# A change to a kernel

A Trainium2 kernel in raw Bass. Each change is traced through the code before it is run; then its result is given, and at the end why.

## The inputs

From the reference program:

~~~python
D_MODEL = 1024
BATCH = 1
SEQ = 256
DEPTH = 2
CTX_LEN = 256
GRID_W = 64
N_MOD = 6
CONV_DIM = 512
CONV_K = 31
MLA_HEADS = 8
Q_LORA = 384
KV_LORA = 256
QK_NOPE = 64
QK_ROPE = 32
V_HEAD = 64
QK_HEAD = QK_NOPE + QK_ROPE
AXIS_PAIRS = QK_ROPE // 4
ROPE_THETA = 10000.0
SOFTMAX_SCALE = 1.0 / math.sqrt(QK_HEAD)
Q_BLOCK = 128
GMLP_DIM = 512
GMLP_GROUPS = 8
GMLP_GROUP_DIM = GMLP_DIM // GMLP_GROUPS
CHUNK = 128
N_BRANCH = 3
COL_Q = 2 * CONV_DIM
COL_KV = COL_Q + Q_LORA
COL_KR = COL_KV + KV_LORA
COL_GM = COL_KR + QK_ROPE
COL_GATE = COL_GM + 2 * GMLP_DIM
IN_DIM = COL_GATE + N_BRANCH * D_MODEL
D_FF = 2816
N_EXPERTS = 8
TOP_K = 2
D_FF_EXPERT = 3584
MOE_BLOCK = 128
N_DENSE_LAYERS = (DEPTH + 1) // 2
N_MOE_LAYERS = DEPTH // 2
RMS_EPS = 1e-6
LN_EPS = 1e-5
kernel_name = "hybrid_conv_mla_gmlp_moe_dit"
~~~

The reference program's inputs, by name, type and shape:

~~~text
x: float32 [1, 256, 1024]
c: float32 [1, 1024]
ctx: float32 [1, 256, 1024]
c_ctx: float32 [1024]
w_mod: float32 [2, 1024, 6144]
b_mod: float32 [2, 6144]
norm_g: float32 [2, 4, 1024]
w_in: float32 [2, 1024, 5792]
b_gate: float32 [2, 3072]
conv_dw: float32 [2, 31, 512]
conv_db: float32 [2, 512]
conv_ln_g: float32 [2, 512]
conv_ln_b: float32 [2, 512]
w_conv_out: float32 [2, 512, 1024]
q_norm_g: float32 [2, 384]
w_uq: float32 [2, 384, 768]
kv_norm_g: float32 [2, 256]
w_ukv: float32 [2, 256, 1024]
w_attn_out: float32 [2, 512, 1024]
gmlp_ln_g: float32 [2, 512]
gmlp_ln_b: float32 [2, 512]
w_spatial: float32 [2, 8, 128, 128]
b_spatial: float32 [2, 8, 128]
w_gmlp_out: float32 [2, 512, 1024]
w_out: float32 [2, 1024, 1024]
ffn_w13: float32 [1, 1024, 5632]
ffn_w2: float32 [1, 2816, 1024]
router_w: float32 [1, 1024, 8]
moe_w13: float32 [1, 8, 1024, 7168]
moe_w2: float32 [1, 8, 3584, 1024]
~~~

## The kernel

This version passes the check below. Parts that the changes do not touch are left out, as marked.

~~~python
from contextlib import ExitStack
import numpy as np
import concourse.bass as bass
from concourse import mybir
F32 = mybir.dt.float32
F32R = mybir.dt.float32r
I32 = mybir.dt.int32
U32 = mybir.dt.uint32
ACT = mybir.ActivationFunctionType
ALU = mybir.AluOpType
AX = mybir.AxisListType
P = 128
D = 1024
KD = D // P
LAT = 256
TOK = 512
LAYERS = 2
HEADS = 8
QK_HEAD = 96
NOPE = 64
VH = 64
# ... lines 22 to 26 left out
FF_TILES = FF // P
FF_GROUPS = (8, 8, 6)
EXPERTS = 8
FFE = 3584
SLOTS = 128
# ... lines 32 to 39 stand in the diff
LN_EPS = 1e-5
PARAMS = (("b_mod", 48), ("norm_g", 32), ("b_gate", 24), ("conv_dw", 4 * TAPS), ("conv_db", 4),
          ("conv_ln_g", 4), ("conv_ln_b", 4), ("q_norm_g", 3), ("kv_norm_g", 2), ("gmlp_ln_g", 4),
          ("gmlp_ln_b", 4))
PCOL = {}
# ... lines 45 to 49 left out
HN = FFE // NB
KQ = HN // P
STEPS = []
for _q in range(1, NB + 1):
    STEPS += [("a", _q, 0), ("turn", _q - 1, 0)]
    if _q == 1:
        STEPS.append(("scatter", 0, 0))
# ... lines 57 to 72 left out
ESPLIT = 6
# ... lines 74 to 76 left out
VECS = 6
MOD_START = 2 * KD
MOD_A = 3
MOD_B = 8
MODS = [(L, g, k) for L in range(LAYERS) for g in range(VECS) for k in range(KD)]
MOD_COL = 256
# ... lines 83 to 102 stand in the diff
        for s in ("gv", "gu"):
            for i in range(4):
                chunks.append((s, L, i))
                accs.append((s, L, i))
        for f in range(8):
            for key, fed in [(("gate", L, f, b), [("gate", L, f, b)]) for b in range(3)] + [
                    (("br", L, f), [("br", L, f, 0), ("br", L, f, 1)]), (("brg", L, f), [("br", L, f, 2)])]:
                chunks.append(key)
                accs += fed
        for f in range(8):
            chunks.append(("out", L, f))
            accs.append(("out", L, f))
        if L == 0:
            k0 = 0
            for g, n in enumerate(FF_GROUPS):
                for k in range(k0, k0 + n):
                    for s in ("fa", "fg"):
# ... lines 120 to 129 left out
CHUNK, ACC, PART = plan()
# ... lines 131 to 137 left out
    def next(self, s, k=1):
        self.n[s] = self.n.get(s, 0) + k
        return self.n[s]
def build(nc, A, out):
    with ExitStack() as ctx:
# ... lines 143 to 155 left out
        rope = place("rope", [P, LAT], F32)
# ... lines 157 to 160 left out
        rstd = place("rstd", [P, TOK], F32)
# ... lines 162 to 181 left out
        ah = place("ah", [P, KD, TOK], F32R)
        al = place("al", [P, KD, TOK], F32R)
# ... lines 184 to 193 left out
        cnh = place("cnh", [P, 5, TOK], F32R)
        cnl = place("cnl", [P, 5, TOK], F32R)
# ... lines 196 to 204 left out
        c32 = place("c32", [P, 5, TOK], F32, w1)
        sq5 = place("sq5", [P, 5, TOK], F32, w1 + 10240)
        csig = place("csig", [P, 2, TOK], F32, w1 + 20480)
        krt = place("krt", [P, 2, TOK], F32, w1 + 24576)
        kT = place("kT", [QK_HEAD, HEADS, TOK], F32, w1)
        V = place("V", [P, 4, HEADS * VH], F32, w1 + 16384)
# ... lines 211 to 277 left out
        before = place("before", [P, 17], F32)
# ... lines 279 to 300 left out
        const_landed = sem("const_landed")
# ... lines 302 to 308 left out
        chunk_used = sem("chunk_used")
        part = sem("part")
# ... lines 311 to 330 left out
        norm_t = sem("norm_t")
        x_hi = sem("x_hi")
        x_lo = sem("x_lo")
        sub_ready = sem("sub_ready")
        sig_ready = sem("sig_ready")
# ... lines 336 to 384 left out
        def p_(L, name, i=0, n=1):
            c = PCOL[name] + i
            return par[L][:, c:c + n]
# ... lines 388 to 411 left out
        def taken(eng, key):
            a = ACC[key]
            eng.wait_ge(acc_free[a % 2], a // 2 + 1)
        n_const = 2
        block = ctx.enter_context(nc.Block())
        @block.sync
        def _(sp):
# ... lines 419 to 433 left out
            for c in range(total):
                for i in range(3):
                    if c == CHUNK[("out", 1, 2 * i + 2)]:
                        sp.wait_ge(chunk_used, CHUNK[("gate", 1, 7, 2)] + 1)
# ... lines 438 to 441 left out
                if c == RAW - 1:
                    sp.dma_start(ident[:], A["ident"]).then_inc(const_landed, 16)
                    sp.dma_start(rope[:], A["rope"]).then_inc(const_landed, 16)
# ... lines 445 to 450 left out
            sp.wait_ge(chunk_used, total)
            sp.dma_start(iota[:], A["iota"]).then_inc(const_landed, 16)
            sp.dma_start(rc[:], A["rc"]).then_inc(const_landed, 16)
            sp.dma_start(rw[:], A["rw"]).then_inc(const_landed, 16)
# ... lines 455 to 474 left out
            for half in range(2):
                sp.wait_ge(fin_ready, KD // 2 * (half + 1))
                ks = slice(KD // 2 * half, KD // 2 * (half + 1))
                sp.dma_start(out[:, ks, :], hres[:, ks, 0:LAT]).then_inc(out_landed, 16)
            sp.wait_ge(out_landed, 32)
        @block.gpsimd
        def _(pool):
# ... lines 482 to 484 left out
            pool.wait_ge(chunk_used, CHUNK[("brg", 0, 7)] + 1)
            for i in range(VECS * KD):
                if i == MOD_B - 1:
                    pool.wait_ge(chunk_used, CHUNK[("out", 0, 0)] + 1)
# ... lines 489 to 491 left out
            pool.wait_ge(chunk_used, len(CHUNK))
# ... lines 493 to 496 left out
        def _(pe):
            n = Counts()
            def mm3(dst, wh, wl, xh, xl, first, last):
                pe.matmul(dst, wh, xh, start=first, stop=False, skip_group_check=True)
                pe.matmul(dst, wh, xl, start=False, stop=False, skip_group_check=True)
                return pe.matmul(dst, wl, xh, start=False, stop=last, skip_group_check=True)
            def weights(key):
                c = CHUNK[key]
                pe.wait_ge(w_lo, c + 1)
                return whi[c % SPLIT], wlo[c % SPLIT]
            def bank(key):
                a = ACC[key]
                if a >= 2:
                    pe.wait_ge(acc_free[a % 2], a // 2)
                return acc_bank[a % 2]
            def column_tile(key, xh, xl, nk, ntok, off=0, acc=None, wait_x=None, signal=chunk_used):
                wh, wl = weights(key)
                b = bank(acc or key)
                for k in range(nk):
                    if wait_x is not None:
                        pe.wait_ge(x_lo, wait_x[k])
                    cols = slice(off + k * P, off + (k + 1) * P)
# ... lines 519 to 532 stand in the diff
                if n.n.get(sumsq_psum):
                    pe.wait_ge(std_ready, n.n[sumsq_psum])
            def add_squares(x, ntok, first, last):
                w = ntok // 4
                for j in range(4):
# ... lines 538 to 540 left out
            def spread_roots(ntok):
                w = ntok // 4
                pe.wait_ge(rs_ready, n.next(rs_ready))
                for j in range(4):
                    mm = pe.matmul(RB[:, j * w:(j + 1) * w], sel8[:, 2 * j:2 * j + 1].broadcast_to([P, P]),
                                   rstd[:, 0:w], start=True, stop=True, skip_group_check=True)
                mm.then_inc(rb_psum, 1)
            def sum_squares(nk, src, ntok, quarters=False):
                stat_bank()
                if quarters:
                    for k in range(nk):
                        pe.wait_ge(sq_ready, n.next(sq_ready))
                        mm = add_squares(src(k), ntok, k == 0, k == nk - 1)
                    mm.then_inc(sumsq_psum, 1)
                    n.next(sumsq_psum)
                    return
                for k in range(nk):
                    pe.wait_ge(sq_ready, n.next(sq_ready))
                    mm = pe.matmul(STAT[:, 0:ntok], ones[:], src(k), start=(k == 0), stop=(k == nk - 1))
                mm.then_inc(sumsq_psum, 1)
                n.next(sumsq_psum)
# ... lines 562 to 590 left out
            xl_seen = 0
            for L in range(LAYERS):
# ... lines 593 to 604 left out
                else:
# ... lines 606 to 614 left out
                            mm.then_inc(sumsq_psum, 1)
                        mod_chunk()
                    n.next(sumsq_psum)
                    spread_roots(TOK)
                    turn_rows(2 * VECS - 2)
# ... lines 620 to 637 stand in the diff
                    for k in range(2):
# ... lines 639 to 654 stand in the diff
                    for hh_ in range(2):
                        b = bank(("uq", L, j, hh_))
                        for k in range(3):
                            cols = slice((k * 2 + hh_) * P, (k * 2 + hh_ + 1) * P)
                            mm = mm3(b[:, 0:nq], wh[:, cols], wl[:, cols], cnh[:, 2 + k, 0:nq],
                                     cnl[:, 2 + k, 0:nq], k == 0, k == 2)
                        mm.then_inc(chunk_used if hh_ else part, 1)
# ... lines 662 to 668 stand in the diff
                        pe.wait_ge(exp_ready, base_u + u - 1)
                    lo, hi = keys_of(t)
                    pe.matmul(sc_bank[u % 2][:, 0:hi - lo], qT_of(j)[:, h, t * P:(t + 1) * P],
                              kT[:, 2 * j + h, lo:hi], start=True, stop=True).then_inc(sc_ready, 1)
                def turn(u):
# ... lines 674 to 676 left out
                        pe.wait_ge(pt_ready, base_u + u)
                    for i in range((hi - lo) // P):
                        mm = pe.transpose(TB[:, i * P:(i + 1) * P], pr[:, u % 2, i * P:(i + 1) * P], ident[:])
                    mm.then_inc(pt_psum, 1)
                def values(u):
# ... lines 682 to 687 stand in the diff
                    for i in range(nk):
                        mm = pe.matmul(o_bank[u % 2][:, 0:VH], pT[:, u % 2, i * P:(i + 1) * P],
                                       V[:, lo // P + i, (2 * j + h) * VH:(2 * j + h + 1) * VH],
                                       start=(i == 0), stop=(i == nk - 1))
                    mm.then_inc(o_psum, 1)
                def outputs(j):
                    pe.wait_ge(o_ready, base_u + (j + 1) * pair_units(L))
                    b = bank(("ot", L, j))
                    for t in range(nq // P):
# ... lines 697 to 708 stand in the diff
                        turn(s - 2)
                    if output_pair(L, s) is not None:
                        outputs(output_pair(L, s))
                    if 3 <= s <= len(units) + 2:
                        values(s - 3)
                    if s and query_pair(L, s) is not None:
                        queries(query_pair(L, s))
# ... lines 716 to 719 left out
                for i in range(4):
                    column_tile(("gv", L, i), ah, al, KD, nq)
                for i in range(4):
                    column_tile(("gu", L, i), ah, al, KD, nq)
# ... lines 724 to 758 left out
                for f in range(8):
# ... lines 760 to 763 left out
                    if f == 0:
                        pe.wait_ge(x_lo, xl_seen)
# ... lines 766 to 768 left out
                xw = [xl_seen + k + 1 for k in range(KD)]
                xl_seen += KD
                for f in range(8):
                    column_tile(("out", L, f), mh, ml, KD, nq, wait_x=xw if f == 0 else None)
# ... lines 773 to 796 left out
                else:
                    spread_roots(nq)
                    sum_squares(KD, lambda k: t16[:, k, 0:nq], nq, quarters=True)
                    spread_roots(nq)
                if L == 0:
                    xw = [xl_seen + k + 1 for k in range(KD)]
                    xl_seen += KD
                    k0 = 0
# ... lines 805 to 811 stand in the diff
                            if k < 2 * KD:
                                mod_chunk()
                            if k in (KD + 2, 2 * KD + 2):
                                turn_rows(VECS + 1 + k // KD)
                        xw2 = [xl_seen + i + 1 for i in range(ng)]
                        xl_seen += ng
                        for f in range(8):
                            column_tile(("f2", g, f), hh, hl, ng, TOK, wait_x=xw2 if f == 0 else None)
# ... lines 820 to 828 left out
            pe.wait_ge(const_landed, 16 * (n_const + 3))
# ... lines 830 to 864 left out
            def product13(which, it, c, count):
                if count is not None:
                    pe.wait_ge((silu_done, h_done)[which], count)
                for k in range(KD):
                    if k % 4 == 0:
                        pe.wait_ge(e_lo, it * EN + (c + k // 4 + 1))
                    wh, wl = ehi[(c + k // 4) % ESPLIT], elo[(c + k // 4) % ESPLIT]
                    cols = slice(k % 4 * HN, (k % 4 + 1) * HN)
# ... lines 873 to 889 left out
            def scatter(it, last):
                pe.wait_ge(y_lo, it * 2 + 1)
                for m in (3,) if last else range(3):
# ... lines 893 to 896 left out
                    cols = slice(half * 512, half * 512 + 512)
# ... lines 898 to 900 left out
            def iteration(it, steps):
                c = EPRE
                for kind, q, half in steps:
# ... lines 904 to 916 left out
                    elif kind == "w2":
# ... lines 918 to 922 left out
                        wh, wl = ehi[c % ESPLIT], elo[c % ESPLIT]
                        for k in range(KQ):
                            cols = slice(k * 512, (k + 1) * 512)
# ... lines 926 to 948 left out
        def _(act):
            n = Counts()
            hi_done = [0]
            def round_to(c_last):
                while hi_done[0] <= min(c_last, len(CHUNK) - 1):
                    c = hi_done[0]
                    act.wait_ge(raw_landed[c % RAW], 16 * (c // RAW + 1))
                    if c >= SPLIT:
                        act.wait_ge(chunk_used, c - SPLIT + 1)
                    nc.scalar.copy(whi[c % SPLIT][:], raw[c % RAW][:]).then_inc(w_hi, 1)
                    hi_done[0] += 1
            def chain(ins):
                ins.then_inc(act_chain, 1)
                act.wait_ge(act_chain, n.next(act_chain))
            def await_acc(key, chunk=None):
                round_to(CHUNK[chunk or key] + 2)
                act.wait_ge(chunk_used, CHUNK[chunk or key] + 1)
                return acc_bank[ACC[key] % 2], acc_free[ACC[key] % 2]
            def await_part(key, chunk):
                round_to(CHUNK[chunk] + 1)
                act.wait_ge(part, PART[key] + 1)
                return acc_bank[ACC[key] % 2], acc_free[ACC[key] % 2]
# ... lines 971 to 975 left out
            def root(ntok, inv_n, which):
                act.wait_ge(sumsq_psum, n.next(sumsq_psum))
                nc.scalar.activation(std[:, 0:ntok], STAT[:, 0:ntok], ACT.Sqrt, bias=eps[:, which:which + 1],
                                     scale=inv_n).then_inc(std_ready, 1)
            def affine_hi(which, ntok, dst, chunks_at=()):
                for k in range(KD):
                    if k in chunks_at:
                        round_to(hi_done[0])
                    for lo, hi, s in streams(ntok):
                        act.wait_ge(norm_t, n.next(norm_t))
# ... lines 986 to 992 left out
            def round_e(it, c):
# ... lines 994 to 996 left out
                nc.scalar.copy(ehi[c % ESPLIT][:], eraw[c % ERAW][:]).then_inc(e_hi, 1)
            def copy_rows(v):
# ... lines 999 to 1001 left out
                nc.scalar.copy(modrow[v % 2][:], mod_bank(v)).then_inc(mod_rows, 1)
# ... lines 1003 to 1005 left out
            for L in range(LAYERS):
                nq = live(L)
                if L == 0:
# ... lines 1009 to 1014 left out
                    round_to(0)
                    affine_hi(0, TOK, ah, (1, 6))
                else:
                    pre_squares(True)
                    root_quarters(TOK)
                    copy_rows(2 * VECS - 2)
                    copy_rows(2 * VECS - 1)
                    affine_hi(0, TOK, ah)
                def low_rank(t, name, ntok):
                    b, free = await_acc((name, L))
# ... lines 1025 to 1030 stand in the diff
                nc.scalar.copy(krt[64:96, 0, LAT:TOK], b[64:96, LAT:TOK]).then_inc(sig_ready, 1)
                for t in range(3):
                    low_rank(2 + t, f"q{t}", nq)
                def low_norm(tiles, ntok, g_name):
# ... lines 1035 to 1065 stand in the diff
                    act.wait_ge(const_landed, 16 * n_const)
                def take_queries(j):
                    for hh_ in range(2):
                        key = ("uq", L, j, hh_)
                        b, free = (await_acc if hh_ else await_part)(key, ("uq", L, j))
# ... lines 1071 to 1081 stand in the diff
                        act.wait_ge(pt_psum, base_u + u + 1)
                        if base_u + u >= 2:
                            act.wait_ge(o_psum, base_u + u - 1)
                        nc.scalar.copy(pT[:, u % 2, 0:hi - lo], TB[:, 0:hi - lo]).then_inc(pt_ready, 1)
                    if s < len(units):
# ... lines 1087 to 1103 left out
                    if out_j is not None:
                        b = acc_bank[ACC[("ot", L, out_j)] % 2]
                        nc.scalar.copy(oh[:, out_j, 0:nq], b[:, 0:nq]).then_inc(x_hi, 1)
                    if s and query_pair(L, s) is not None:
                        take_queries(query_pair(L, s))
                for i in range(4):
                    b, free = await_acc(("gv", L, i))
                    nc.scalar.activation(vT[:, i, 0:nq], b[:, 0:nq], ACT.Gelu_apprx_tanh).then_inc(free, 1)
                for i in range(4):
                    b, free = await_acc(("gu", L, i))
                    nc.scalar.activation(uT[:, i, 0:nq], b[:, 0:nq], ACT.Gelu_apprx_tanh).then_inc(free, 1)
# ... lines 1115 to 1120 left out
                    if i == 2:
                        for k in range(4):
                            act.wait_ge(norm_t, n.next(norm_t))
                            nc.scalar.activation(vT[:, k, 0:nq], vT[:, k, 0:nq], ACT.Identity,
                                                 bias=p_(L, "gmlp_ln_b", k),
                                                 scale=p_(L, "gmlp_ln_g", k)).then_inc(vt_ready, 1)
                round_to(CHUNK[("gu", L, 3)] + 2)
                for c in range(nq // P):
                    act.wait_ge(vt_psum, n.next(vt_psum))
                    nc.scalar.copy(vtok[:, c, :], TB[:]).then_inc(vtok_ready, 1)
# ... lines 1131 to 1133 left out
                for i in range(4):
                    act.wait_ge(sp_done, 4 * L + i + 1)
                    nc.scalar.copy(gmh[:, i, 0:nq], uT[:, i, 0:nq]).then_inc(x_hi, 1)
                for f in range(8):
                    for b_ in range(3):
                        b, free = await_acc(("gate", L, f, b_))
                        nc.scalar.activation(gsig[:, b_, 0:nq], b[:, 0:nq], ACT.Sigmoid,
                                             bias=p_(L, "b_gate", 8 * b_ + f)).then_inc(free, 1)
                        if (f, b_) == (0, 0):
                            root(nq, 1.0 / CONV, 1)
                        if (f, b_) == (0, 1):
                            for i in range(4):
                                act.wait_ge(norm_t, n.next(norm_t))
                                nc.scalar.activation(vT[:, i, 0:nq], cacc[:, i, 0:nq], ACT.Silu,
                                                     bias=p_(L, "conv_ln_b", i),
                                                     scale=p_(L, "conv_ln_g", i)).then_inc(vt_ready, 1)
                                act.wait_ge(vt_ready, 8 * L + 4 + i + 1)
                                nc.scalar.copy(uch[:, i, 0:nq], vT[:, i, 0:nq]).then_inc(x_hi, 1)
                    round_to(CHUNK[("brg", L, f)] + 2)
                    act.wait_ge(norm_t, n.next(norm_t))
                    nc.scalar.copy(mh[:, f, 0:nq], msum[:, f % 2, 0:nq]).then_inc(x_hi, 1)
                for f in range(8):
                    b, free = await_acc(("out", L, f))
                    nc.scalar.copy(y16[:, f, 0:nq], b[:, 0:nq]).then_inc(free, 1)
                    act.wait_ge(free, ACC[("out", L, f)] // 2 + 1)
# ... lines 1159 to 1169 left out
                if L == 0:
# ... lines 1171 to 1174 left out
                    for g, ng in enumerate(FF_GROUPS):
                        for i in range(ng):
                            k = k0 + i
                            b, free = await_acc(("fa", k))
                            if k >= 2:
                                taken(act, ("fg", k - 2))
                            nc.scalar.activation(fsil[:, k % 2, :], b[:], ACT.Silu).then_inc(free, 1)
                            round_to(CHUNK[("fg", k)] + 2)
                            taken(act, ("fg", k))
                            nc.scalar.copy(hh[:, i, :], fh[:, k % 2, :]).then_inc(x_hi, 1)
                            if k in (KD, 2 * KD):
                                copy_rows(VECS + 1 + k // KD)
                        for f in range(8):
                            b, free = await_acc(("f2", g, f))
                            if g == 2:
                                act.wait_ge(free, ACC[("f2", g, f)] // 2 + 1)
# ... lines 1191 to 1197 left out
            for k in range(KD):
                act.wait_ge(norm_t, n.next(norm_t))
# ... lines 1200 to 1202 left out
            nc.scalar.copy(lgT[:], MISC[0:8, 0:LAT]).then_inc(lgt_ready, 1)
# ... lines 1204 to 1213 left out
            def copy_slots(k):
                act.wait_ge(st_psum, k)
                nc.scalar.copy(STr[:], MISC[:, 0:2 * P].rearrange("p (t s) -> p t s", t=2)).then_inc(st_ready, 1)
# ... lines 1217 to 1238 left out
            def iteration(it, steps):
                c = EPRE
                for kind, q, half in steps:
                    if (kind, half) == ("scatter", 1):
                        copy_slots(it + 2)
                    elif kind == "turn":
                        act.wait_ge(hT_psum, it * NB + (q + 1))
                        nc.scalar.copy(hTh[:], ps[4][:].rearrange("p (k s) -> p k s", k=KQ)).then_inc(hT_hi, 1)
# ... lines 1247 to 1273 left out
        def _(dve):
# ... lines 1275 to 1277 left out
            def rest_to(c_last):
                while lo_done[0] <= min(c_last, len(CHUNK) - 1):
                    c = lo_done[0]
                    dve.wait_ge(w_hi, c + 1)
                    dve.tensor_tensor(wlo[c % SPLIT][:], raw[c % RAW][:], whi[c % SPLIT][:].bitcast(F32),
                                      ALU.subtract).then_inc(w_lo, 1)
                    lo_done[0] += 1
            def chain(ins):
                ins.then_inc(dve_chain, 1)
                dve.wait_ge(dve_chain, n.next(dve_chain))
            def await_acc(key, chunk=None):
                rest_to(CHUNK[chunk or key] + 2)
                dve.wait_ge(chunk_used, CHUNK[chunk or key] + 1)
                return acc_bank[ACC[key] % 2], acc_free[ACC[key] % 2]
            def await_part(key, chunk):
                rest_to(CHUNK[chunk] + 1)
                dve.wait_ge(part, PART[key] + 1)
                return acc_bank[ACC[key] % 2], acc_free[ACC[key] % 2]
            def invert(ntok):
                dve.wait_ge(std_ready, n.next(std_ready))
                chain(dve.reciprocal(rstd[:, 0:ntok], std[:, 0:ntok]))
            def invert_quarters(ntok):
                dve.wait_ge(std_ready, n.next(std_ready))
                dve.reciprocal(rstd[:, 0:ntok // 4], std[:, 0:ntok // 4]).then_inc(rs_ready, 1)
                dve.wait_ge(rb_psum, n.next(rb_psum))
            def lo_of(dst, x, hi_part):
                dve.wait_ge(x_hi, n.next(x_hi))
                dve.tensor_tensor(dst, x, hi_part.bitcast(F32), ALU.subtract).then_inc(x_lo, 1)
            def modulated(which, ntok, dst_h, dst_l, chunks_at=()):
                sts = streams(ntok)
                for k in range(KD + 1):
                    if k in chunks_at:
                        rest_to(lo_done[0])
                    if k < KD:
                        for lo, hi, s in sts:
                            dve.scalar_tensor_tensor(t16[:, k, lo:hi], hres[:, k, lo:hi],
                                                     modc[:, 2 * which, s, k:k + 1], RB[:, lo:hi],
                                                     ALU.mult, ALU.mult).then_inc(norm_t, 1)
                    if k and dst_l is not None:
                        for i, (lo, hi, s) in enumerate(sts):
# ... lines 1318 to 1322 left out
                            if i == len(sts) - 1:
                                ins.then_inc(x_lo, 1)
# ... lines 1325 to 1334 left out
            def taps(count):
                for _ in range(count):
                    if not taps_left:
                        return
                    L, i, t = min(taps_left[:2], key=lambda x: (x[2], x[1]))
                    taps_left.remove([L, i, t])
                    if t + 1 < TAPS:
                        taps_left.insert(0, [L, i, t + 1])
                    ns = live(L) // LAT
                    src = up[:, i, 0:ns, t:t + LAT]
                    acc = cacc[:, i, 0:ns * LAT].rearrange("p (s t) -> p s t", s=ns)
                    w = p_(L, "conv_dw", TAPS * i + t)
                    if t == 0:
                        ins = dve.tensor_scalar(acc, src, w, p_(L, "conv_db", i), ALU.mult, ALU.add)
                    else:
                        dve.wait_ge(tap_done[i], (TAPS - 1) * L + t)
                        ins = dve.scalar_tensor_tensor(acc, src, w, acc, ALU.mult, ALU.add)
                    ins.then_inc(tap_done[i] if t < TAPS - 1 else conv_sum, 1)
            def modulation(L, lo, hi):
                dve.wait_ge(modcol_done, VECS * L + hi // 8)
                cols = column_bank(VECS * L + lo // 8)[:, MOD_COL:MOD_COL + 96].rearrange("p (m s) -> p s m", s=2)
# ... lines 1356 to 1360 left out
                for s in range(2):
                    for w in range(2):
                        scale, gate = slice(24 * w + 8, 24 * w + 16), slice(24 * w + 16, 24 * w + 24)
                        if lo <= scale.start < hi:
                            chain(dve.scalar_tensor_tensor(modc[:, 2 * w, s, :], modT[:, s, scale], 1.0,
                                                           p_(L, "norm_g", 16 * w, 8), ALU.add, ALU.mult))
                        if lo <= gate.start < hi:
                            chain(dve.tensor_tensor(modc[:, 2 * w + 1, s, :], modT[:, s, gate],
                                                    p_(L, "norm_g", 16 * w + 8, 8), ALU.mult))
# ... lines 1370 to 1372 left out
            for L in range(LAYERS):
# ... lines 1374 to 1377 left out
                    modulation(0, 0, 16)
                    dve.wait_ge(xt_landed, 16)
                modulated(0, TOK, ah, al, (1, 2, 8) if L == 0 else ())
                if L:
# ... lines 1382 to 1409 stand in the diff
                    dve.tensor_tensor(up[:, i, 0:ns, PAD:PAD + LAT],
                                      b[:, 0:nq].rearrange("p (s t) -> p s t", s=ns),
                                      csig[:, i % 2, 0:nq].rearrange("p (s t) -> p s t", s=ns),
# ... lines 1413 to 1425 stand in the diff
                    for hh_ in range(2):
                        key = ("uq", L, j, hh_)
                        b, free = (await_acc if hh_ else await_part)(key, ("uq", L, j))
                        dve.wait_ge(sig_ready, n.next(sig_ready))
                        chain(dve.tensor_tensor(rstd[64:96, 0:LAT], b[96:128, 0:LAT], rope[96:128, :], ALU.mult))
                        chain(dve.tensor_tensor(rstd[64:96, LAT:TOK], b[64:96, 0:LAT], rope[64:96, :], ALU.mult))
# ... lines 1432 to 1440 stand in the diff
                        dve.wait_ge(sc_ready, base_u + s + 1)
                        chain(dve.tensor_reduce(rowmax[:, i:i + 1], sc_bank[i][:, 0:hi - lo], AX.X, ALU.max))
                        dve.tensor_scalar(negmax[:, i:i + 1], rowmax[:, i:i + 1], -SCALE, None,
                                          ALU.mult).then_inc(negmax_ready, 1)
# ... lines 1445 to 1450 left out
                    taps(TAPS_UNIT[L])
# ... lines 1452 to 1464 left out
                def centre(x):
                    chain(dve.tensor_scalar(rstd[:, 0:nq], STAT[:, 0:nq], 1.0 / CONV, None, ALU.mult))
                    for i in range(4):
                        dve.tensor_tensor(x[:, i, 0:nq], x[:, i, 0:nq], rstd[:, 0:nq], ALU.subtract).then_inc(sub_ready, 1)
# ... lines 1469 to 1476 left out
                for i in range(4):
                    dve.tensor_tensor(vT[:, i, 0:nq], vT[:, i, 0:nq], rstd[:, 0:nq], ALU.mult).then_inc(norm_t, 1)
# ... lines 1479 to 1485 left out
                for i in range(4):
# ... lines 1487 to 1492 left out
                    dve.tensor_tensor(uT[:, i, 0:nq], uT[:, i, 0:nq], msum[:, i % 2, 0:nq], ALU.mult).then_inc(sp_done, 1)
# ... lines 1494 to 1497 left out
                for i in range(4):
                    dve.tensor_tensor(cacc[:, i, 0:nq], cacc[:, i, 0:nq], rstd[:, 0:nq], ALU.mult).then_inc(norm_t, 1)
# ... lines 1500 to 1502 left out
                for f in range(8):
# ... lines 1504 to 1506 left out
                    for b_ in range(3):
                        key = ("br", L, f, b_)
                        b, free = (await_part(key, ("br", L, f)) if b_ == 0 else
                                   await_acc(key, (("br", L, f) if b_ == 1 else ("brg", L, f))))
                        if b_ == 0:
                            for gb in range(3):
                                taken(dve, ("gate", L, f, gb))
                            dve.tensor_tensor(m0, b[:, 0:nq], gsig[:, 0, 0:nq], ALU.mult).then_inc(free, 1)
                        else:
                            dve.tensor_tensor(gsig[:, b_, 0:nq], b[:, 0:nq], gsig[:, b_, 0:nq],
                                              ALU.mult).then_inc(free, 1)
                        dve.wait_ge(free, ACC[key] // 2 + 1)
                    chain(dve.tensor_tensor(m0, m0, gsig[:, 1, 0:nq], ALU.add))
                    dve.tensor_tensor(m0, m0, gsig[:, 2, 0:nq], ALU.add).then_inc(norm_t, 1)
# ... lines 1521 to 1526 left out
                if L == 0:
# ... lines 1528 to 1530 left out
                    for g, ng in enumerate(FF_GROUPS):
                        for i in range(ng):
                            k = k0 + i
                            rest_to(CHUNK[("fa", k)] + 2)
                            b, free = await_acc(("fg", k))
                            taken(dve, ("fa", k))
                            dve.tensor_tensor(fh[:, k % 2, :], b[:], fsil[:, k % 2, :], ALU.mult).then_inc(free, 1)
                            taken(dve, ("fg", k))
                            lo_of(hl[:, i, :], fh[:, k % 2, :], hh[:, i, :])
                        for f in range(8):
                            b, free = await_acc(("f2", g, f))
                            if g == 0:
                                dve.tensor_copy(y16[:, f, :], b[:]).then_inc(free, 1)
                            else:
                                dve.tensor_tensor(y16[:, f, :], b[:], y16[:, f, :], ALU.add).then_inc(free, 1)
# ... lines 1546 to 1551 left out
            dve.wait_ge(const_landed, 16 * (n_const + 3))
# ... lines 1553 to 1562 left out
            def hidden(it, c, q):
                dve.wait_ge(e_used, it * EN + (c + 2))
                dve.wait_ge(silu_done, it * NB + (q + 1))
                dve.tensor_tensor(hq[:], acc_bank[1][:], sact[:], ALU.mult).then_inc(h_done, 1)
# ... lines 1567 to 1580 left out
            dve.tensor_tensor(mask[:], oh1[:], oh2[:], ALU.add).then_inc(mask_ready, 1)
# ... lines 1582 to 1639 left out
            def add_rows(it, last):
                for m in (3,) if last else range(3):
                    t, cols = m % 2, slice(m // 2 * 512, m // 2 * 512 + 512)
# ... lines 1643 to 1648 left out
            def iteration(it, steps):
                c = EPRE
                for kind, q, half in steps:
# ... lines 1652 to 1660 left out
                    elif kind == "w2":
                        rest_next(it, c + ESPLIT, steps)
                        if q == NB - 1:
                            dve.wait_ge(y_hi, it * 2 + (half + 1))
                            cols = slice(half * 512, half * 512 + 512)
# ... lines 1666 to 1692 left out
COL_KR = COL_KV + 256
# ... lines 1694 to 1696 left out
def tiles(w):
# ... lines 1698 to 1702 left out
def dense_chunk(a, key):
    kind, L = key[0], key[1]
# ... lines 1705 to 1708 left out
    if kind == "kr":
        kr = w_in[L, :, COL_KR:COL_KR + 32]
# ... lines 1711 to 1716 left out
        return tiles((w[:, :, :NOPE] if kind == "uk" else w[:, :, NOPE:]).reshape(256, 512))
# ... lines 1718 to 1788 left out
~~~

## The check

Each version is built for the chip and then run in the instruction-level simulator with its race detector on. The run must end, and the outputs must be finite and agree with the reference within bounds. A version can fail by a data race, a semaphore race, a deadlock, NaN or inf, wrong values, a read of memory that it has not written, or a refusal by the build. The simulator fills memory that was never written with NaN and refuses most reads of bytes that still belong to an earlier tile.

## Change 1, to the kernel above

~~~diff
--- before.py
+++ after.py
@@ -32,8 +32,10 @@
 CH = 1024
 RAW = 4
 SPLIT = 3
-TAPS_CA = (5, 5, 5, 5)
-TAPS_UNIT = (2, 3)
+TAPS_IN = {"ca0": (2, 1), "cg1": (4, 2), "ca1": (3, 1), "kv0": (5, 6), "kv1": (5, 6), "kr": (3, 4), "q0": (5, 3),
+           "q1": (5, 3), "q2": (5, 3), "cg2": (3, 2), "ca2": (2, 1), "cg3": (2, 1), "ca3": (3, 1), "uk": (5, 5),
+           "uv": (3, 4)}
+TAPS_UNIT = (1, 3)
 TAPS_GV = 5
 SCALE = QK_HEAD ** -0.5
 RMS_EPS = 1e-6
@@ -83,20 +85,18 @@
 def plan():
     chunks, accs = [], []
     for L in range(LAYERS):
-        for t in ("kv0", "kv1", "kr", "q0", "q1", "q2"):
-            chunks.append((t, L))
-            accs.append((t, L))
-        for i in range(4):
-            for s in ("cg", "ca"):
-                chunks.append((s, L, i))
-                accs.append((s, L, i))
+        for t in (("cg", L, 0), ("ca", L, 0), ("cg", L, 1), ("ca", L, 1), ("kv0", L), ("kv1", L), ("kr", L),
+                  ("q0", L), ("q1", L), ("q2", L), ("cg", L, 2), ("ca", L, 2), ("cg", L, 3), ("ca", L, 3)):
+            chunks.append(t)
+            accs.append(t)
         chunks.append(("uk", L))
         accs += [("uk", L, j) for j in range(4)]
-        chunks.append(("uv", L))
-        accs += [("uv", L, t) for t in range(4)]
         for j in range(4):
             chunks.append(("uq", L, j))
             accs += [("uq", L, j, h) for h in range(2)]
+            if j == 0:
+                chunks.append(("uv", L))
+                accs += [("uv", L, t) for t in range(4)]
             if j > L:
                 accs.append(("ot", L, j - 1 - L))
         accs += [("ot", L, j) for j in range(3 - L, 4)]
@@ -519,14 +519,15 @@
                     mm = mm3(b[:, 0:ntok], wh[:, cols], wl[:, cols], xh[:, k, 0:ntok], xl[:, k, 0:ntok],
                              k == 0, k == nk - 1)
                 mm.then_inc(signal, 1)
-            def column_pair(keys, xh, xl, wait_x):
+            def column_pair(keys, xh, xl, wait_x, ntok):
                 ws = [weights(key) for key in keys]
                 bs = [bank(key) for key in keys]
                 for k in range(KD):
                     pe.wait_ge(x_lo, wait_x[k])
                     cols = slice(k * P, (k + 1) * P)
                     for (wh, wl), b in zip(ws, bs):
-                        mm = mm3(b[:], wh[:, cols], wl[:, cols], xh[:, k, :], xl[:, k, :], k == 0, k == KD - 1)
+                        mm = mm3(b[:, 0:ntok], wh[:, cols], wl[:, cols], xh[:, k, 0:ntok], xl[:, k, 0:ntok],
+                                 k == 0, k == KD - 1)
                         if k == KD - 1:
                             mm.then_inc(chunk_used, 1)
             def stat_bank():
@@ -620,18 +621,21 @@
                     turn_rows(2 * VECS - 1)
                 xw = [xl_seen + k + 1 for k in range(KD)]
                 xl_seen += KD
-                column_pair((("kv0", L), ("kv1", L)), ah, al, xw)
-                column_tile(("kr", L), ah, al, KD, TOK)
+                column_pair((("cg", L, 0), ("ca", L, 0)), ah, al, xw, nq)
+                column_tile(("cg", L, 1), ah, al, KD, nq)
+                column_tile(("ca", L, 1), ah, al, KD, nq)
+                for t in ("kv0", "kv1", "kr"):
+                    column_tile((t, L), ah, al, KD, TOK)
                 for t in ("q0", "q1", "q2"):
                     column_tile((t, L), ah, al, KD, nq)
-                for i in range(4):
-                    column_tile(("cg", L, i), ah, al, KD, nq)
-                    column_tile(("ca", L, i), ah, al, KD, nq)
-                    if i == 0:
-                        sum_squares(2, lambda k: sq5[:, k, :], TOK)
-                    if i == 1:
-                        sum_squares(3, lambda k: sq5[:, 2 + k, 0:nq], nq)
-                pe.wait_ge(x_lo, xl_seen + 2)
+                column_tile(("cg", L, 2), ah, al, KD, nq)
+                sum_squares(2, lambda k: sq5[:, k, :], TOK)
+                column_tile(("ca", L, 2), ah, al, KD, nq)
+                sum_squares(3, lambda k: sq5[:, 2 + k, 0:nq], nq)
+                column_tile(("cg", L, 3), ah, al, KD, nq)
+                column_tile(("ca", L, 3), ah, al, KD, nq)
+                xl_seen += 5
+                pe.wait_ge(x_lo, xl_seen)
                 wh, wl = weights(("uk", L))
                 for j in range(4):
                     b = bank(("uk", L, j))
@@ -639,16 +643,6 @@
                         cols = slice(k * 512 + j * P, k * 512 + (j + 1) * P)
                         mm = mm3(b[:], wh[:, cols], wl[:, cols], cnh[:, k, :], cnl[:, k, :], k == 0, k == 1)
                     mm.then_inc(chunk_used if j == 3 else part, 1)
-                wh, wl = weights(("uv", L))
-                for t in range(4):
-                    b = bank(("uv", L, t))
-                    ts = slice(t * P, (t + 1) * P)
-                    for k in range(2):
-                        mm = mm3(b[:], cnh[:, k, ts], cnl[:, k, ts], wh[:, k * 512:(k + 1) * 512],
-                                 wl[:, k * 512:(k + 1) * 512], k == 0, k == 1)
-                    mm.then_inc(chunk_used if t == 3 else part, 1)
-                xl_seen += 5
-                pe.wait_ge(x_lo, xl_seen)
                 units = UNITS[L]
                 def queries(j):
                     wh, wl = weights(("uq", L, j))
@@ -662,7 +656,7 @@
                 def scores(u):
                     j, h, t = units[u]
                     if (h, t) == (0, 0):
-                        taken(pe, ("uv", L, 3))
+                        taken(pe, ("uk", L, 3))
                         taken(pe, ("uq", L, j, 0))
                         taken(pe, ("uq", L, j, 1))
                     if base_u + u >= 2:
@@ -682,6 +676,8 @@
                     j, h, t = units[u]
                     lo, hi = keys_of(t)
                     nk = (hi - lo) // P
+                    if u == 0:
+                        taken(pe, ("uv", L, 3))
                     pe.wait_ge(pt_ready, base_u + u + 1)
                     if base_u + u >= 2:
                         pe.wait_ge(o_ready, base_u + u - 1)
@@ -697,12 +693,19 @@
                         mm = pe.transpose(b[:, t * P:(t + 1) * P], otok[:, t, :], ident[:])
                     mm.then_inc(ot_psum, 1)
                 base_u = 0 if L == 0 else len(UNITS[0])
+                queries(0)
+                wh, wl = weights(("uv", L))
+                for t in range(4):
+                    b = bank(("uv", L, t))
+                    ts = slice(t * P, (t + 1) * P)
+                    for k in range(2):
+                        mm = mm3(b[:], cnh[:, k, ts], cnl[:, k, ts], wh[:, k * 512:(k + 1) * 512],
+                                 wl[:, k * 512:(k + 1) * 512], k == 0, k == 1)
+                    mm.then_inc(chunk_used if t == 3 else part, 1)
                 stat_bank()
                 if L == 0:
                     pe.wait_ge(const_landed, 16 * n_const)
                 for s in range(len(units) + 4):
-                    if s == 0:
-                        queries(0)
                     if s < len(units):
                         scores(s)
                     if 2 <= s <= len(units) + 1:
@@ -805,7 +808,7 @@
                     for g, ng in enumerate(FF_GROUPS):
                         for k in range(k0, k0 + ng):
                             if k == 0:
-                                column_pair((("fa", 0), ("fg", 0)), ah, al, xw)
+                                column_pair((("fa", 0), ("fg", 0)), ah, al, xw, TOK)
                             else:
                                 column_tile(("fa", k), ah, al, KD, TOK)
                                 column_tile(("fg", k), ah, al, KD, TOK)
@@ -1025,6 +1028,14 @@
                     nc.scalar.copy(c32[:, t, 0:ntok], b[:, 0:ntok]).then_inc(free, 1)
                     act.wait_ge(free, ACC[(name, L)] // 2 + 1)
                     nc.scalar.activation(sq5[:, t, 0:ntok], c32[:, t, 0:ntok], ACT.Square).then_inc(sq_ready, 1)
+                def conv_gate(i):
+                    b, free = await_acc(("cg", L, i))
+                    if i >= 2:
+                        taken(act, ("ca", L, i - 2))
+                    nc.scalar.activation(csig[:, i % 2, 0:nq], b[:, 0:nq], ACT.Sigmoid).then_inc(free, 1)
+                    round_to(CHUNK[("ca", L, i)] + 2)
+                conv_gate(0)
+                conv_gate(1)
                 low_rank(0, "kv0", TOK)
                 low_rank(1, "kv1", TOK)
                 b, free = await_acc(("kr", L))
@@ -1035,31 +1046,21 @@
                     for t in tiles:
                         act.wait_ge(norm_t, n.next(norm_t))
                         nc.scalar.copy(cnh[:, t, 0:ntok], sq5[:, t, 0:ntok]).then_inc(x_hi, 1)
-                for i in range(4):
-                    b, free = await_acc(("cg", L, i))
-                    if i >= 2:
-                        taken(act, ("ca", L, i - 2))
-                    nc.scalar.activation(csig[:, i % 2, 0:nq], b[:, 0:nq], ACT.Sigmoid).then_inc(free, 1)
-                    round_to(CHUNK[("ca", L, i)] + 2)
-                    if i == 1:
-                        root(TOK, 1.0 / 256, 0)
-                        low_norm((0, 1), TOK, "kv_norm_g")
-                    if i == 2:
-                        root(nq, 1.0 / 384, 0)
-                        low_norm((2, 3, 4), nq, "q_norm_g")
+                conv_gate(2)
+                root(TOK, 1.0 / 256, 0)
+                low_norm((0, 1), TOK, "kv_norm_g")
+                root(nq, 1.0 / 384, 0)
+                low_norm((2, 3, 4), nq, "q_norm_g")
+                conv_gate(3)
                 act.wait_ge(x_lo, XLO_0 * L + 13)
-                taken(act, ("ca", L, 3))
+                taken(act, ("kr", L))
+                chain(nc.scalar.copy(kT[64:96, :, :], krt[64:96, 0:1, :].broadcast_to([32, HEADS, TOK])))
+                round_to(CHUNK[("uk", L)] + 1)
                 for j in range(4):
                     key = ("uk", L, j)
                     b, free = await_part(key, ("uk", L)) if j < 3 else await_acc(key, ("uk", L))
                     chain(nc.scalar.copy(kT[0:64, 2 * j, :], b[0:64, :]))
                     nc.scalar.copy(kT[0:64, 2 * j + 1, :], b[64:128, :]).then_inc(free, 1)
-                taken(act, ("kr", L))
-                chain(nc.scalar.copy(kT[64:96, :, :], krt[64:96, 0:1, :].broadcast_to([32, HEADS, TOK])))
-                for t in range(4):
-                    key = ("uv", L, t)
-                    b, free = await_part(key, ("uv", L)) if t < 3 else await_acc(key, ("uv", L))
-                    nc.scalar.copy(V[:, t, :], b[:]).then_inc(free, 1)
                 units = UNITS[L]
                 base_u = 0 if L == 0 else len(UNITS[0])
                 if L == 0:
@@ -1071,11 +1072,15 @@
                         if nq == TOK:
                             nc.scalar.copy(qT_of(j)[64:96, hh_, LAT:TOK], b[64:96, LAT:TOK])
                         nc.scalar.copy(qT_of(j)[0:64, hh_, 0:nq], b[0:64, 0:nq]).then_inc(sig_ready, 1)
+                taken(act, ("ca", L, 3))
+                take_queries(0)
+                for t in range(4):
+                    key = ("uv", L, t)
+                    b, free = await_part(key, ("uv", L)) if t < 3 else await_acc(key, ("uv", L))
+                    nc.scalar.copy(V[:, t, :], b[:]).then_inc(free, 1)
                 for s in range(len(units) + 4):
                     if L == 0 and s >= KD and s % KD == 0 and s <= len(units):
                         copy_rows(1 + s // KD)
-                    if s == 0:
-                        take_queries(0)
                     if 2 <= s <= len(units) + 1:
                         u = s - 2
                         lo, hi = keys_of(units[u][2])
@@ -1382,28 +1387,7 @@
                     modulation(1, 16, 48)
                 chain(dve.memset(up[:, :, :, 0:PAD], 0.0))
                 chain(dve.memset(up[:, :, :, PAD + LAT:], 0.0))
-                for t in ("kv0", "kv1"):
-                    rest_to(CHUNK[(t, L)] + 2)
-                b, free = await_acc(("kr", L))
-                if L == 0:
-                    dve.wait_ge(const_landed, 16 * n_const)
-                dve.wait_ge(sig_ready, n.next(sig_ready))
-                chain(dve.tensor_tensor(krt[64:96, 1, 0:LAT], b[96:128, 0:LAT], rope[96:128, :], ALU.mult))
-                chain(dve.tensor_tensor(krt[64:96, 0, 0:LAT], b[64:96, 0:LAT], rope[64:96, :], ALU.mult))
-                dve.tensor_tensor(krt[64:96, 0, 0:LAT], krt[64:96, 0, 0:LAT], krt[64:96, 1, 0:LAT],
-                                  ALU.add).then_inc(free, 1)
-                for t in range(3):
-                    rest_to(CHUNK[(f"q{t}", L)] + 2)
-                def low_norm(tiles, ntok, name):
-                    invert(ntok)
-                    for i, t in enumerate(tiles):
-                        dve.scalar_tensor_tensor(sq5[:, t, 0:ntok], c32[:, t, 0:ntok], p_(L, name, i),
-                                                 rstd[:, 0:ntok], ALU.mult, ALU.mult).then_inc(norm_t, 1)
-                    dve.wait_ge(norm_t, n.next(norm_t, len(tiles)))
-                    for i, t in enumerate(tiles):
-                        lo_of(cnl[:, t, 0:ntok], sq5[:, t, 0:ntok], cnh[:, t, 0:ntok])
-                for i in range(4):
-                    rest_to(CHUNK[("cg", L, i)] + 2)
+                def conv_input(i):
                     b, free = await_acc(("ca", L, i))
                     taken(dve, ("cg", L, i))
                     ns = nq // LAT
@@ -1413,13 +1397,45 @@
                                       ALU.mult).then_inc(free, 1)
                     taken(dve, ("ca", L, i))
                     taps_left.append([L, i, 0])
-                    taps(TAPS_CA[i])
-                    if i == 1:
-                        low_norm((0, 1), TOK, "kv_norm_g")
-                    if i == 2:
-                        low_norm((2, 3, 4), nq, "q_norm_g")
-                rest_to(CHUNK[("uk", L)] + 2)
-                rest_to(CHUNK[("uv", L)] + 2)
+                    taps(TAPS_IN[f"ca{i}"][L])
+                def low_norm(tiles, ntok, name):
+                    invert(ntok)
+                    for i, t in enumerate(tiles):
+                        dve.scalar_tensor_tensor(sq5[:, t, 0:ntok], c32[:, t, 0:ntok], p_(L, name, i),
+                                                 rstd[:, 0:ntok], ALU.mult, ALU.mult).then_inc(norm_t, 1)
+                    dve.wait_ge(norm_t, n.next(norm_t, len(tiles)))
+                    for i, t in enumerate(tiles):
+                        lo_of(cnl[:, t, 0:ntok], sq5[:, t, 0:ntok], cnh[:, t, 0:ntok])
+                rest_to(CHUNK[("cg", L, 0)] + 2)
+                conv_input(0)
+                rest_to(CHUNK[("cg", L, 1)] + 2)
+                taps(TAPS_IN["cg1"][L])
+                conv_input(1)
+                for t in ("kv0", "kv1"):
+                    rest_to(CHUNK[(t, L)] + 2)
+                    taps(TAPS_IN[t][L])
+                b, free = await_acc(("kr", L))
+                if L == 0:
+                    dve.wait_ge(const_landed, 16 * n_const)
+                dve.wait_ge(sig_ready, n.next(sig_ready))
+                chain(dve.tensor_tensor(krt[64:96, 1, 0:LAT], b[96:128, 0:LAT], rope[96:128, :], ALU.mult))
+                chain(dve.tensor_tensor(krt[64:96, 0, 0:LAT], b[64:96, 0:LAT], rope[64:96, :], ALU.mult))
+                dve.tensor_tensor(krt[64:96, 0, 0:LAT], krt[64:96, 0, 0:LAT], krt[64:96, 1, 0:LAT],
+                                  ALU.add).then_inc(free, 1)
+                taps(TAPS_IN["kr"][L])
+                for t in ("q0", "q1", "q2"):
+                    rest_to(CHUNK[(t, L)] + 2)
+                    taps(TAPS_IN[t][L])
+                rest_to(CHUNK[("cg", L, 2)] + 2)
+                taps(TAPS_IN["cg2"][L])
+                low_norm((0, 1), TOK, "kv_norm_g")
+                conv_input(2)
+                rest_to(CHUNK[("cg", L, 3)] + 2)
+                low_norm((2, 3, 4), nq, "q_norm_g")
+                taps(TAPS_IN["cg3"][L])
+                conv_input(3)
+                rest_to(CHUNK[("uk", L)] + 1)
+                taps(TAPS_IN["uk"][L])
                 units = UNITS[L]
                 base_u = 0 if L == 0 else len(UNITS[0])
                 def turn_queries(j):
@@ -1432,9 +1448,10 @@
                         dve.tensor_tensor(qT_of(j)[64:96, hh_, 0:LAT], rstd[64:96, 0:LAT], rstd[64:96, LAT:TOK],
                                           ALU.add).then_inc(free, 1)
                         taken(dve, key)
+                turn_queries(0)
+                rest_to(CHUNK[("uv", L)] + 2)
+                taps(TAPS_IN["uv"][L])
                 for s in range(len(units) + 4):
-                    if s == 0:
-                        turn_queries(0)
                     if s < len(units):
                         lo, hi = keys_of(units[s][2])
                         i = s % 2
~~~

### Trace

**1. Hunks in order.**
- Constants: `TAPS_CA` becomes `TAPS_IN`, a pair per layer. `TAPS_UNIT` is (1, 3).
- `plan()`: the chunk and accumulator order is now cg0, ca0, cg1, ca1, kv0, kv1, kr, q0, q1, q2, cg2, ca2, cg3, ca3, uk, uq0, uv, uq1 and so on.
- `column_pair`: gains `ntok`, so it covers `b[:, 0:ntok]`.
- PE input part: new tile order, two `sum_squares` around ca2, and one `x_lo` wait of +5 before uk.
- PE uv: moves behind `queries(0)`. `scores` waits for uk3, and `values(0)` waits for uv3.
- The fa/fg pair passes `TOK`.
- ACT: `conv_gate(i)` is new; gates 0 and 1 come first, gate 2 comes before both roots and norms, gate 3 after them. The kT rope rows move before uk, and V moves behind `take_queries(0)`.
- DVE: `conv_input(i)` is new, taps are spread out, `low_norm` sits between other calls, and `turn_queries(0)` precedes the uv rest.

**2. Chunk numbers in layer 0.** cg0=0, ca0=1, cg1=2, ca1=3, kv0=4, kv1=5, kr=6, q0=7, q1=8, q2=9, cg2=10, ca2=11, cg3=12, ca3=13, uk=14, uq0=15, uv=16. Accumulators 0 to 13 have the same numbers, uk takes 14 to 17, uq0 takes 18 and 19, and uv takes 20 to 23. PE issues in this order, so `chunk_used` counts match. The code that builds PART is left out; `part` increments come in the order of `accs`.

**3. First trips.** Can the cg0/ca0 pair start? PE needs `w_lo` 2. ACT's `await_acc` of cg0 rounds to chunk 2 before it waits for `chunk_used` 1, and DVE's `rest_to(CHUNK[("cg", L, 0)] + 2)` follows that. The pair runs. ACT frees bank 0, then `round_to(3)` needs `chunk_used` 1. DVE's `conv_input(0)` does `rest_to(3)`, which needs `w_hi` 4, and that increment is supplied. cg1 (acc 2) needs `acc_free[0]` 1 from ACT, and ca1 (acc 3) needs `acc_free[1]` 1 from DVE. Both arrive without a circle.

**4. Middle trips.** kv0 (acc 4) needs `acc_free[0]` 2, from gate 1. kv1 (acc 5) needs `acc_free[1]` 2, from `conv_input(1)`. That call's `rest_to(5)` needs `w_hi` 6, given by ACT's `round_to(CHUNK[("ca", L, 1)] + 2)`, which is 5. DVE's kr step waits for `sig_ready`, which ACT raises after copying krt. q1 (acc 8) waits for kr's free, the fourth on bank 0. ACT's `low_rank` for q2 rounds to 11. These steps proceed.

**5. Overlays in w1.** c32 is bytes 0 to 10240, sq5 10240 to 20480, csig 20480 to 24576, and krt 24576 to 28672. kT is 0 to 16384, and V 16384 to 24576. Could the earlier rope copy into kT overwrite live c32 or sq5? ACT first waits `x_lo` at `XLO_0 * L + 13`, in layer 0 eight for the modulated input plus five for the low-rank rests, so DVE's reads are over. krt lies outside kT. Could V overwrite csig? `taken(act, ("ca", L, 3))` stands before the V copies and follows DVE's last csig read. The moved writes are ordered.

**6. ACT around gates 2 and 3.** `conv_gate(2)` calls `await_acc(("cg", L, 2))`, rounding to 12, and ends with `round_to(CHUNK[("ca", L, i)] + 2)`, which is 13. Chunks 0 to 13 are rounded, so `w_hi` is 14. Next come `root`, `low_norm((0, 1), ...)`, `root`, `low_norm((2, 3, 4), ...)`, then `conv_gate(3)`. `root` waits `sumsq_psum` and writes std; `low_norm` waits `norm_t` and copies to cnh. Neither calls `round_to`. Chunk 14 is first rounded inside `conv_gate(3)`, by `await_acc(("cg", L, 3))`, which rounds to 14.

**7. DVE at the same place.** `rest_to(CHUNK[("cg", L, 2)] + 2)` is 12, needing `w_hi` 13: available. `low_norm((0, 1), ...)` follows and matches ACT's first norm. `conv_input(2)` does `rest_to(13)`, needing `w_hi` 14: available; its `chunk_used` 12 comes from ca2, which needs `w_lo` 12 and `acc_free[1]` 5, both present.

The next line is `rest_to(CHUNK[("cg", L, 3)] + 2)`, which is `rest_to(14)`. With `lo_done` at 14, it issues `dve.wait_ge(w_hi, 15)`. Only after this does DVE reach `low_norm((2, 3, 4), nq, "q_norm_g")`.

**8. Does anything else supply `w_hi` 15?** The increment is printed in ACT's `round_to`. Everything ACT does from gate 2 to gate 3 is printed, and no such call lies between. An earlier rounding of chunk 14 would need `chunk_used` 12, meaning ca2 used, while ACT asked only for chunk 13 by the end of gate 2. ACT is held in `low_norm((2, 3, 4), ...)` at `act.wait_ge(norm_t, n.next(norm_t))`, for the q tile's product. DVE issues that product after its `w_hi` wait.

So ACT waits for DVE's `norm_t`, and DVE waits for ACT's `w_hi`. PE cannot break the circle: its increments touch neither semaphore. It can finish cg3, whose weights (12) are ready and whose bank cg2 freed, and ca3 (13), whose bank DVE freed in `conv_input(2)`. It then waits for uk's weights and `x_lo`.

**9. Was the circle there before?** The removed DVE loop called the q norm at the end of trip i=2, before trip 3's `rest_to(CHUNK[("cg", L, 3)] + 2)`. ACT reached its q norm with ca2+2 rounded, and DVE had asked for no more. The new order places the larger request first.

**10. Remaining places.** uk0 (acc 14) needs cg3's free, and uk1 (15) needs ca3's. `values(0)` has `taken(pe, ("uv", L, 3))`. Taps per layer before the units total 55 and 43; the lines that finish the remainder are left out. These lie beyond the stop or alter nothing before it.

**11. Weighing.** The circle in steps 6 to 8 does not depend on timing: each wait precedes, in its own program, the increment that the other needs. It is met in layer 0, before any output. No earlier race or unwritten read appears in the printed lines. The forecast is a deadlock between ACT's q-norm wait on `norm_t` and DVE's wait on `w_hi` 15.

Verdict before the run: it deadlocks (chance of passing: 3 in 100).

### Result

The version deadlocked.

~~~text
DeadlockException: Deadlock detected!
simulate(): machine quiescent with 13 timeline(s) still parked — deadlock:
  Core 0: DVE waits for ACT, ACT waits for DVE.
  The program has branches, so an instruction said to be still to come may never run.
  Core 0: DVE is stuck at I-13230 (TensorTensor, kernel.py:1287): w_hi (Sem109) is 14 and must be >= 15. ACT I-10504 (TensorCopy, kernel.py:961) would add 1, but comes 4 instructions after I-10497, where ACT is stuck; 205 more instructions would add to it.
  Core 0: ACT is stuck at I-10497 (TensorCopy, kernel.py:1048): norm_t (Sem158) is 18 and must be >= 19. DVE I-13234 (TensorScalarPtr, kernel.py:1404) would add 1, but comes 2 instructions after I-13230, where DVE is s
~~~

## Trying a fix

Steps 6 to 8 found this fault. DVE's line (`w_hi` 14, needing 15) is `rest_to(14)` for cg3; ACT's (`norm_t` 18, needing 19) is the first q tile in `low_norm`. The message is cut after that. DVE's q norm must precede that rest.

~~~diff
--- before.py
+++ after.py
@@ -1431,6 +1431,6 @@
                 low_norm((0, 1), TOK, "kv_norm_g")
                 conv_input(2)
+                low_norm((2, 3, 4), nq, "q_norm_g")
                 rest_to(CHUNK[("cg", L, 3)] + 2)
-                low_norm((2, 3, 4), nq, "q_norm_g")
                 taps(TAPS_IN["cg3"][L])
                 conv_input(3)
~~~

DVE now gives the three q products after `conv_input(2)`, so ACT can finish its norm and round chunk 14 in `conv_gate(3)`. PE needs only `w_lo` 13 and 14 for cg3 and ca3, already supplied. The following uk, uq0 and uv requests also find their roundings, and layer 1 has the same order. No count or space changes. A hidden fault in left-out overlays or in the later unit loop remains the risk. Chance of passing: 85 in 100.

The patched version passed the check.

The pass confirms the cause and the reordering in both layers; the patched version was not run on a chip. It cures the fault and adds no wait. It gives up only the early rest of chunk 14 ahead of the q norm. "must precede" is too strong: ACT rounding chunk 14 before its q norm would also do. "PE needs only `w_lo`" is false: `bank` also waits for `acc_free`.

## Why change 1 failed

A request for a chunk may stand ahead of a norm's product only if the other engine rounds that chunk without needing the product. The removed loop kept this: its q norm ended trip 2. A chip would hang too (not run): the code's own waits are unsatisfiable, and the Trainium skill's page "Debugging Trainium Hangs" names such waits as a usual cause. The rule comes from the code.

The trace in hindsight. The forecast was right, with the right cause. Steps 6 to 8 decided it, and they hold.

PART's numbering and the end of the taps rest on lines left out. The patched version, which keeps the moved kT and V writes and the new tap counts, shows that these do not fail the check.

To carry over. When calls are reordered on either of two engines where one rounds weight chunks ahead and the other consumes them, compare, at each handshake between them, the highest chunk the consumer has asked for with the highest the producer has rounded by then.
